# A change to a kernel

A Trainium2 kernel in raw Bass. Each change is traced through the code before it is run; then its result is given, and at the end why.

## The inputs

From the reference program:

~~~python
D_MODEL = 1024
BATCH = 1
SEQ = 2048
DEPTH = 1
CHUNK = 64
N_META = 16
PREFIX_LEN = 128
HEAD_DIM = 64
A_HEADS = 8
A_KV_HEADS = 2
A_GROUP = A_HEADS // A_KV_HEADS
WINDOW = 128
WINDOW_CHUNKS = WINDOW // CHUNK
B_HEADS = 8
Q_BLOCK = 128
D_MIX = (A_HEADS + B_HEADS) * HEAD_DIM
N_BUCKETS = 32
MAX_DISTANCE = 128
N_GROUPS = 4
EXPERTS_PER_GROUP = 8
N_EXPERTS = N_GROUPS * EXPERTS_PER_GROUP
TOP_K_IN_GROUP = 2
D_EXPERT = 512
MOE_BLOCK = 128
LN_EPS = 1e-5
DN_ALPHA = (2 * DEPTH) ** 0.25
DN_BETA = (8 * DEPTH) ** -0.25
N_IN = 2 * A_HEADS * 0 + A_HEADS * HEAD_DIM + 2 * A_KV_HEADS * HEAD_DIM + 3 * B_HEADS * HEAD_DIM + B_HEADS
kernel_name = "hybrid_swa_sink_fox_hmoe_block"
_drawn_inputs = setup_inputs
def setup_inputs(seed: int = 0) -> dict:
    key = jax.random.key(seed)
    ks = jax.random.split(key, 24)
    f32 = jnp.float32
    def nrm(k, shape, scale):
        return jax.random.normal(k, shape, f32) * scale
    return {
        'x': nrm(ks[0], (BATCH, SEQ, D_MODEL), 1.0),
        'meta': nrm(ks[1], (N_META, D_MODEL), 1.0),
        'ln_in_g': 1.0 + nrm(ks[2], (D_MODEL,), 0.02),
        'ln_in_b': nrm(ks[3], (D_MODEL,), 0.02),
        'rel_bias': nrm(ks[4], (N_BUCKETS, A_HEADS), 0.5),
        'w_in': nrm(ks[5], (DEPTH, D_MODEL, N_IN), D_MODEL ** -0.5),
        'b_f': jnp.linspace(1.0, 6.0, B_HEADS, dtype=f32)[None, :] + nrm(ks[6], (DEPTH, B_HEADS), 0.1),
        'sinks': nrm(ks[7], (DEPTH, A_HEADS), 0.5),
        'w_o': nrm(ks[8], (DEPTH, D_MIX, D_MODEL), D_MIX ** -0.5 * DN_BETA),
        'ln1_g': 1.0 + nrm(ks[9], (DEPTH, D_MODEL), 0.02),
        'ln1_b': nrm(ks[10], (DEPTH, D_MODEL), 0.02),
        'w_rg': nrm(ks[11], (DEPTH, D_MODEL, N_GROUPS), D_MODEL ** -0.5),
        'b_rg': nrm(ks[12], (DEPTH, N_GROUPS), 0.01),
        'w_re': nrm(ks[13], (DEPTH, D_MODEL, N_EXPERTS), D_MODEL ** -0.5),
        'b_re': nrm(ks[14], (DEPTH, N_EXPERTS), 0.01),
        'w_e_gate': nrm(ks[15], (DEPTH, N_EXPERTS, D_MODEL, D_EXPERT), D_MODEL ** -0.5),
        'w_e_up': nrm(ks[16], (DEPTH, N_EXPERTS, D_MODEL, D_EXPERT), D_MODEL ** -0.5),
        'w_e_down': nrm(ks[17], (DEPTH, N_EXPERTS, D_EXPERT, D_MODEL), D_EXPERT ** -0.5 * DN_BETA),
        'ln2_g': 1.0 + nrm(ks[18], (DEPTH, D_MODEL), 0.02),
        'ln2_b': nrm(ks[19], (DEPTH, D_MODEL), 0.02),
    }
def setup_inputs(seed=0):
    import zlib
    import numpy as np
    out = dict(_drawn_inputs(seed))
    spreads = {}
    factors = {'meta': 8.022,
     'sinks': 64.0,
     'b_rg': 7.108,
     'b_re': 19.711,
     'ln2_g': 8.469,
     'ln2_b': 8.271}
    for name, (base, spread) in spreads.items():
        noise = np.random.default_rng([zlib.crc32(name.encode()), seed]).standard_normal(out[name].shape)
        drawn = base * np.exp(spread * noise) if base else spread * noise
        out[name] = __import__('jax').numpy.asarray(drawn.astype(out[name].dtype))
    for name, factor in factors.items():
        out[name] = (out[name] * factor).astype(out[name].dtype)
    return out
~~~

## The kernel

This version passes the check below. Parts that the changes do not touch are left out, as marked.

~~~python
import math
from contextlib import ExitStack
import concourse.bass as bass
from concourse import mybir
ALU = mybir.AluOpType
ACT = mybir.ActivationFunctionType
AX = mybir.AxisListType
F32 = mybir.dt.float32
F32R = mybir.dt.float32r
I32 = mybir.dt.int32
U32 = mybir.dt.uint32
P = 128
D = 1024
KT = D // P
SEQ = 2048
META = 16
TOK = SEQ + META
TILES = SEQ // P
HD = 64
A_HEADS = 8
A_KV = 2
B_HEADS = 8
# ... lines 23 to 35 left out
SBT = 512
SBS = SEQ // SBT
CHUNKS = (N_IN - B_HEADS) // P
Q_CHUNKS = [0, 1, 2, 3, 6, 7, 8, 9]
K_CHUNKS = [4, 10, 11, 12, 13]
# ... lines 41 to 52 left out
class Space:
# ... lines 54 to 61 left out
    def sem(self, name):
        self.cleared.append(self.nc.alloc_semaphore(name=f"{self.phase}_{name}"))
        return self.cleared[-1]
    def clear(self):
        if self.cleared:
            self.nc.clear_and_free_semaphores(self.cleared)
            self.nc.all_engine_barrier()
    def pool_dma_sem(self, name):
        return self.sems.enter_context(self.nc.semaphore(f"{self.phase}_{name}"))
# ... lines 71 to 74 left out
WINDOW_QUAD = 4
WINDOW_FIRST = WINDOW_PAD + WINDOW_QUAD * P + META
WINDOW_QUERIES = 3
# ... lines 78 to 81 left out
    tiles, at = {}, 0
# ... lines 83 to 99 left out
    for kv in range(A_KV):
# ... lines 101 to 103 left out
def load_window_queries(sp, t, ahead, n):
    q_raw, slot = window_tiles(ahead)["q_raw"], n % WINDOW_QUERIES
# ... lines 106 to 126 left out
def phase_project(nc, sems, ident, t, gates, ahead):
    with ExitStack() as ctx:
        m = Space(nc, ctx, "proj", sems)
        V_COLS = (1 + 4) * P
        VW = V_COLS + B_HEADS
        GW = 2 * P
# ... lines 133 to 160 left out
        forget, b_forget, one = gates["forget"], gates["b_forget"], gates["one"]
# ... lines 162 to 194 left out
        META_N = 4
# ... lines 196 to 202 left out
        block = ctx.enter_context(nc.Block())
# ... lines 204 to 245 left out
        def _(sp):
            def load_x(n):
                src = t["meta"] if n == META_N else t["x"][0, (n - (n > META_N)) * P:(n - (n > META_N) + 1) * P, :]
                rows = META if n == META_N else P
                wait(sp, normed, n - 1)
                sp.dma_start(xt[0:rows, n % 2], src).then_inc(x_in[n % 2], 16)
            def load_wv(piece):
                wait(sp, w_split, piece - 1)
                ks = slice(2 * piece, 2 * piece + 2)
                dst = w_raw[:, piece % 2, 0:2 * VW].rearrange("p (k n) -> p k n", n=VW)
                src = t["w_in"][0].rearrange("(k p) n -> p k n", p=P)[:, ks]
                sp.dma_start(dst[:, :, 0:P], src[:, :, V_CHUNKS[0] * P:(V_CHUNKS[0] + 1) * P]).then_inc(w_in[piece % 2], 16)
                sp.dma_start(dst[:, :, P:VW], src[:, :, V_CHUNKS[1] * P:N_IN]).then_inc(w_in[piece % 2], 16)
            def load_w(G):
                chunks = CHUNK_GROUPS[G % GROUPS]
                wait(sp, w_split, W_PIECES + G - 1)
                dst = w_raw[:, G % 2].rearrange("p (k n) -> p k n", n=GW)[:, :, 0:len(chunks) * P]
# ... lines 263 to 283 left out
            for sb in range(SBS):
                for i in range(QK):
                    if sb + 1 < SBS and i in NORM_AT:
                        load_x(tile_n(4 * (sb + 1) + NORM_AT[i]))
                    if starts_group(i):
                        G = group_of(sb, i) + 2
# ... lines 290 to 309 left out
        def _(pool):
# ... lines 311 to 326 left out
            def store_chunk(sb, i):
                c, u, slot = QK_CHUNKS[i], ring_of_chunk(sb, i), qk_slot(sb, i)
                if c in Q_CHUNKS:
                    row, first, dst = Q_CHUNKS.index(c) * P, sb * SBT, t["qT"]
                else:
                    row, first, dst = K_CHUNKS.index(c) * P, META + sb * SBT, t["kT"]
                pool.wait_ge(chunk_out, u + 1)
                if sb % 2 == 0:
                    pool.dma_start(dst[row:row + P, first:first + SBT], qk_out[:, slot]).then_inc(qk_stored[slot], 16)
# ... lines 336 to 369 left out
        def _(act):
# ... lines 371 to 435 left out
            for sb in range(SBS):
# ... lines 437 to 439 left out
                for i in range(QK):
# ... lines 441 to 454 left out
                    if ends_group(i):
                        G = group_of(sb, i) + 2
# ... lines 457 to 461 left out
        def _(dve):
# ... lines 463 to 476 left out
            def turn_low(T):
                dve.wait_ge(hT_high, tile_n(T) + 1)
                at = hT_slot(T) * P
                nc.vector.tensor_tensor(hT_lo[:, :, at:at + P], ps_hT[:], hT_hi[:, :, at:at + P].bitcast(F32),
                                        ALU.subtract).then_inc(hT_split, 1)
            def wv_low(piece):
                dve.wait_ge(w_high, piece + 1)
                ks = slice(2 * piece, 2 * piece + 2)
                nc.vector.tensor_tensor(wv_lo[:, ks], w_raw[:, piece % 2, 0:2 * VW].rearrange("p (k n) -> p k n", n=VW),
                                        wv_hi[:, ks].bitcast(F32), ALU.subtract).then_inc(w_split, 1)
            def weights_low(G):
                width = len(CHUNK_GROUPS[G % GROUPS]) * P
                dve.wait_ge(w_high, W_PIECES + G + 1)
                nc.vector.tensor_tensor(w_lo[:, G % 2, :, 0:width],
                                        w_raw[:, G % 2].rearrange("p (k n) -> p k n", n=GW)[:, :, 0:width],
                                        w_hi[:, G % 2, :, 0:width].bitcast(F32), ALU.subtract).then_inc(w_split, 1)
# ... lines 493 to 522 left out
            nc.vector.tensor_tensor(mT[:, :, META:2 * META], ps_hT[:, :, 0:META], mT[:, :, 0:META].bitcast(F32),
                                    ALU.subtract).then_inc(hT_split, 1)
# ... lines 525 to 532 left out
            for sb in range(SBS):
# ... lines 534 to 539 left out
                for i in range(QK):
                    if sb + 1 < SBS and i in NORM_AT:
                        norm(tile_n(4 * (sb + 1) + NORM_AT[i]))
                    if ends_group(i):
                        G = group_of(sb, i) + 2
# ... lines 545 to 571 left out
        def _(pe):
# ... lines 573 to 580 left out
            def value_products(vi, turn_after=None, turned=None):
# ... lines 582 to 585 left out
                for k in range(KT):
                    if vi == 0 and k % 2 == 0:
                        pe.wait_ge(w_split, k // 2 + 1)
                    if T is None:
                        high, low = mT[:, k, 0:META], mT[:, k, META:2 * META]
                    else:
                        at = hT_slot(T) * P
                        high, low = hT_hi[:, k, at:at + P], hT_lo[:, k, at:at + P]
# ... lines 594 to 679 left out
def load_head(sp, t, ahead, h):
    k_raw, q_raw, v_raw = raw_head(ahead)
    row, first = (A_KV + h) * HD, SBT + META
    for i, cols in enumerate((slice(0, first), slice(first, TOK))):
        for half in range(2):
            sp.dma_start(k_raw[half * HD:half * HD + HD, cols], t["kT"][row:row + HD, cols]).then_inc(ahead["k_in"][i], 16)
    row = (A_HEADS + h) * HD
    for i, cols in enumerate((slice(0, SBT), slice(SBT, SEQ))):
        for half in range(2):
            sp.dma_start(q_raw[half * HD:half * HD + HD, cols], t["qT"][row:row + HD, cols]).then_inc(ahead["q_in"][i], 16)
    cols = slice((A_KV + h) * HD, (A_KV + h + 1) * HD)
    sp.dma_start(v_raw[:, 0:TILES], t["v"][META:TOK, cols].rearrange("(b p) d -> p b d", p=P)).then_inc(ahead["v_in"], 16)
    sp.dma_start(v_raw[0:META, TILES], t["v"][0:META, cols]).then_inc(ahead["v_in"], 16)
def phase_window(nc, sems, ident, t, gates, ahead):
    with ExitStack() as ctx:
        m = Space(nc, ctx, "win", sems)
        PREV = META + CHUNK
        SPAN = PREV + P
        PAD = WINDOW_PAD
        QUAD = WINDOW_QUAD
        S_BANKS, T_BANKS = 3, 3
        win = window_tiles(ahead)
        k_raw = m.sb("k_raw", [P, A_KV, PAD + TOK])
        k_first, q_raw, v_prev, v_cur = win["k_first"], win["q_raw"], win["v_prev"], win["v_cur"]
        far, sink, bias, bias0 = win["far"], win["sink"], win["bias"], win["bias0"]
        k_hi = m.sb("k_hi", [P, A_KV, TILES, SPAN], F32R)
        k_lo = m.sb("k_lo", [P, A_KV, TILES, SPAN], F32R)
        q_two = m.sb("q_two", [P, 3, A_HEADS, P], F32R)
# ... lines 708 to 714 left out
        oT = m.sb("oT", [P, A_KV, 4 * P])
        o = m.sb("o", [P, 2, A_HEADS * HD])
        forget, b_forget, one = gates["forget"], gates["b_forget"], gates["one"]
# ... lines 718 to 720 left out
        ps_o = [m.ps(f"ps_o{i}", [P, 4 * P]) for i in range(A_KV)]
# ... lines 722 to 727 left out
        k_high = m.sem("k_high")
        k_split = m.sem("k_split")
        q_in = ahead["win_q_in"]
        v_in = ahead["win_v_in"]
        q_high = m.sem("q_high")
        q_split = m.sem("q_split")
# ... lines 734 to 749 left out
        block = ctx.enter_context(nc.Block())
        LAST = TILES + 3
        def rounds(body):
            for n in range(LAST):
                body(n)
        def is_tile(n):
            return 0 <= n < TILES
        def windows(kv, quad, tensor):
            tiles = slice(QUAD * quad, QUAD * (quad + 1))
            keys = k_first if quad == 0 else k_raw[:]
            raw = keys[:, kv]
            return ((bass.AP(raw.tensor, raw.offset + QUAD * quad * P,
                             [list(raw.ap[0]), [P, QUAD], [1, SPAN - META]]), tensor[:, kv, tiles, META:SPAN]),
                    (keys[:, kv, PAD:PAD + META].unsqueeze(1).to_broadcast([P, QUAD, META]), tensor[:, kv, tiles, 0:META]))
        @block.sync
        def _(sp):
            load_window_keys(sp, t, k_raw, k_in[1])
            for n in range(3, TILES):
                sp.wait_ge(q_split, n - 2)
                load_window_queries(sp, t, ahead, n)
                if n >= WINDOW_VALUES:
                    sp.wait_ge(pv_used, 2 * (n - 3))
                    load_window_values(sp, t, ahead, n)
            sp.wait_ge(fox_zeroed, 1)
            load_head(sp, t, ahead, 0)
# ... lines 775 to 781 stand in the diff
                if n in (TILES // 2, TILES - 1):
# ... lines 783 to 788 stand in the diff
        @block.scalar
        def _(act):
            def keys_high(quad):
                act.wait_ge(k_in[min(quad, 1)], 16 * 2 * A_KV)
                for kv in range(A_KV):
                    for src, dst in windows(kv, quad, k_hi):
                        nc.scalar.activation(dst, src, ACT.Copy).then_inc(k_high, 1)
            def queries_high(n):
                act.wait_ge(q_in[n % WINDOW_QUERIES], 32 * (n // WINDOW_QUERIES + 1))
                wait(act, s_done, 4 * (n - 2))
                nc.scalar.activation(q_two[:, n % 3], q_raw[:, n % WINDOW_QUERIES], ACT.Copy).then_inc(q_high, 1)
# ... lines 800 to 821 left out
            def body(n):
                if n < TILES // QUAD - 1:
                    keys_high(n + 1)
                if n == 3:
                    act.wait_ge(dstep, 1)
                    nc.scalar.activation(fa[:], forget[:], ACT.Abs).then_inc(fstep, 1)
                if n == 4:
                    act.wait_ge(fstep, 1)
                    nc.scalar.activation(fa[:], fa[:], ACT.Exp, scale=-1.0).then_inc(fstep, 1)
                if n == 5:
                    act.wait_ge(fstep, 2)
                    nc.scalar.activation(fa[:], fa[:], ACT.Ln, bias=one[:]).then_inc(fstep, 1)
                for half in range(2):
                    if is_tile(n - 1):
                        exponentials(n - 1, half)
                    if half == 0 and is_tile(n - 3):
                        copy_outputs(n - 3, 1)
                    if is_tile(n - 2):
                        copy_turned(n - 2, half)
                if is_tile(n - 1):
                    sink_exponentials(n - 1)
                if is_tile(n + 2):
                    queries_high(n + 2)
                if is_tile(n - 2):
                    copy_outputs(n - 2, 0)
            rounds(body)
        @block.vector
        def _(dve):
            nc.vector.memset(oT[:], 0.0).then_inc(zeroed, 1)
            def keys_low(quad):
                dve.wait_ge(k_high, 4 * (quad + 1))
                for kv in range(A_KV):
                    for (src, dst), (_, high) in zip(windows(kv, quad, k_lo), windows(kv, quad, k_hi)):
                        nc.vector.tensor_tensor(dst, src, high.bitcast(F32), ALU.subtract).then_inc(k_split, 1)
            def queries_low(n):
                dve.wait_ge(q_high, n + 1)
                nc.vector.tensor_tensor(q_two[HD:P, n % 3], q_raw[HD:P, n % WINDOW_QUERIES], q_two[HD:P, n % 3].bitcast(F32),
                                        ALU.subtract).then_inc(q_split, 1)
# ... lines 860 to 869 left out
            def maxima(n):
# ... lines 871 to 874 left out
                nc.vector.tensor_tensor(gap[:, n % 3], sink[:], top[:, n % 3], ALU.subtract).then_inc(gapped, 1)
# ... lines 876 to 886 left out
                total = ps_o[kv][:].rearrange("p (h d) -> p h d", d=P)[:, :, HD:HD + 1].squeeze(2)
                nc.vector.tensor_tensor(inv[:, n % 3, heads], total, esink[:, n % 3, heads], ALU.add).then_inc(summed, 1)
                dve.wait_ge(summed, 2 * n + kv + 1)
                nc.vector.reciprocal(inv[:, n % 3, heads], inv[:, n % 3, heads]).then_inc(inverse, 1)
                dve.wait_ge(inverse, 2 * n + kv + 1)
                nc.vector.tensor_tensor(o[:, n % 2].rearrange("p (h d) -> p h d", d=HD)[:, heads],
                                        ps_o[kv][:].rearrange("p (h d) -> p h d", d=P)[:, :, 0:HD],
                                        inv[:, n % 3, heads].unsqueeze(2).to_broadcast([P, 4, HD]),
                                        ALU.mult).then_inc(o_ready, 1)
            queries_low(0)
            keys_low(0)
# ... lines 898 to 905 stand in the diff
                    divide(n - 3, 0)
                if is_tile(n):
                    add_bias(n, 2)
                if is_tile(n - 2):
                    copy_turned(n - 2, 0)
                if is_tile(n):
                    add_bias(n, 3)
                    maxima(n)
                if is_tile(n - 3):
# ... lines 915 to 922 stand in the diff
                    dve.wait_ge(dstep, 1)
                    dve.wait_ge(fstep, 1)
                    nc.vector.tensor_scalar(forget[:], forget[:], 0.0, None, ALU.min).then_inc(dstep, 1)
                if n == 6:
                    dve.wait_ge(fstep, 3)
                    dve.wait_ge(dstep, 2)
                    nc.vector.tensor_tensor(forget[:], fa[:], forget[:], ALU.subtract).then_inc(dstep, 1)
                if n == 7:
                    dve.wait_ge(dstep, 3)
                    nc.vector.tensor_tensor_scan(fa[:], one[:].to_broadcast([B_HEADS, TOK]), forget[:], 0.0,
                                                 ALU.mult, ALU.add).then_inc(dstep, 1)
            rounds(body)
        @block.tensor
        def _(pe):
            def scores(n, pair):
                if pair == 0:
                    pe.wait_ge(q_split, n + 1)
                    if n % QUAD == 0:
                        pe.wait_ge(k_split, 4 * (n // QUAD + 1))
                wait(pe, biased, 2 * (4 * n + pair - S_BANKS + 1))
                for j in range(2):
                    h = 2 * pair + j
                    kv = h // (A_HEADS // A_KV)
                    out = ps_s[(4 * n + pair) % S_BANKS][:, j, 0:SPAN]
                    nc.tensor.matmul(out, q_two[:, n % 3, h], k_hi[:, kv, n], start=True, stop=False)
                    done = nc.tensor.matmul(out, q_two[:, n % 3, h], k_lo[:, kv, n], start=False, stop=True)
                done.then_inc(s_done, 1)
            def turn(n, i):
# ... lines 951 to 956 left out
                for j, h in enumerate(range(4 * (i // 2), 4 * (i // 2) + 4)):
# ... lines 958 to 980 left out
            def body(n):
                if is_tile(n):
                    scores(n, 0)
                if is_tile(n - 3):
                    values(n - 3, 1)
                if is_tile(n):
                    scores(n, 1)
                    scores(n, 2)
                if is_tile(n - 3):
                    turn_back(n - 3, 0)
                if is_tile(n - 2):
                    turn(n - 2, 0)
                    turn(n - 2, 1)
                if is_tile(n):
                    scores(n, 3)
                if is_tile(n - 3):
                    turn_back(n - 3, 1)
                if is_tile(n - 2):
                    turn(n - 2, 2)
                    values(n - 2, 0)
                    turn(n - 2, 3)
# ... lines 1002 to 1014 left out
def phase_forget(nc, sems, ident, t, ahead):
    with ExitStack() as ctx:
        m = Space(nc, ctx, "fox", sems)
        GROUPS4 = TILES // 4
        UNITS = B_HEADS * GROUPS4
        BLOCKS = TILES + 1
        MASK = -2.0 ** 100
        R_BANKS, T_BANKS = 3, 4
        P_SLOTS = 6
        LAG = 4
        PIECES = 4
        FIRST = SBT + META
        units = [(h, g) for h in range(B_HEADS) for g in range(GROUPS4)]
# ... lines 1028 to 1038 left out
        back_at = {blocks_before[n + 1] + LAG + 1: n for n in range(UNITS - 1)}
        row_at = [[sum(P * (4 * g + i + 1) + META for i in range(j)) for j in range(5)] for g in range(GROUPS4)]
        k_raw, q_raw, v_raw = raw_head(ahead)
        k_hi = m.sb("k_hi", [P, 2, TOK], F32R)
        k_lo = m.sb("k_lo", [P, 2, TOK], F32R)
        q_two = m.sb("q_two", [P, 2, SEQ], F32R)
        v_two = m.sb("v_two", [P, 2, BLOCKS, 2 * HD], F32R)
# ... lines 1046 to 1069 left out
        k_high = m.sem("k_high")
        q_high = m.sem("q_high")
        v_high = m.sem("v_high")
        k_split = m.sem("k_split")
        q_split = m.sem("q_split")
        v_split = m.sem("v_split")
# ... lines 1076 to 1089 left out
        block = ctx.enter_context(nc.Block())
        K_COLS = [slice(0, FIRST)] + [slice(SBT * i + META, SBT * (i + 1) + META) for i in range(1, PIECES)]
        Q_COLS = [slice(SBT * i, SBT * (i + 1)) for i in range(PIECES)]
        V_ROWS = [slice(0, 8), slice(8, BLOCKS)]
        SPLITS = [("v", 0), ("k", 0), ("q", 0), ("v", 1)] + [(what, i) for i in range(1, PIECES) for what in "kq"]
        def steps():
            SPREAD = 0.7
            for n in range(-1, UNITS):
                events = []
                if n + 1 < UNITS:
                    g = units[n + 1][1]
                    ahead = range(rows_before[n + 1], rows_before[n + 2])
                    rate = SPREAD / len(ahead)
                    events += [(rate * (i + 0.5), "scores", r) for i, r in enumerate(ahead)]
                    for j in range(4):
                        done = sum(len(row_chunks(4 * g + i)) for i in range(j + 1))
                        events.append((rate * (done + 0.4), "tops", 4 * (n + 1) + j))
                        mine = [r for r in range(pieces_before[n + 1], pieces_before[n + 2]) if pieces[r][1] == j]
                        events += [(rate * (done + 0.8) + 0.14 * SPREAD * (i + 0.5) / len(mine), "exp", r)
                                   for i, r in enumerate(mine)]
                if n < 0:
                    events += [(0.5 + 0.01 * i, "split", (0, what, which)) for i, (what, which) in enumerate(SPLITS)
                               if (what, which) not in (("k", 0), ("q", 0))]
                if n >= 0:
                    now = range(blocks_before[n], blocks_before[n + 1])
                    events += [((i + 0.5) / len(now), "block", k) for i, k in enumerate(now)]
                    head, g = units[n]
                    if g in (1, 2) and head + 1 < B_HEADS:
                        mine = SPLITS[4 * (g - 1):4 + 6 * (g - 1)]
                        events += [((i + 0.5) / len(mine), "split", (head + 1, *one)) for i, one in enumerate(mine)]
                for _, what, which in sorted(events, key=lambda event: event[0]):
                    yield what, which
        ring = []
        for what, which in steps():
            if what == "scores":
                ring.append(("row", which))
            elif what == "block" and which in back_at:
                ring.append(("back", back_at[which]))
        ring.append(("back", UNITS - 1))
        ring_of = {use: place for place, use in enumerate(ring)}
        @block.sync
        def _(sp):
            def load_keys(h, cols, i):
                row = (A_KV + h) * HD
                for half in range(2):
                    sp.dma_start(k_raw[half * HD:half * HD + HD, cols], t["kT"][row:row + HD, cols]).then_inc(k_in[i], 16)
            def load_queries(h, cols, i):
                row = (A_HEADS + h) * HD
                for half in range(2):
                    sp.dma_start(q_raw[half * HD:half * HD + HD, cols], t["qT"][row:row + HD, cols]).then_inc(q_in[i], 16)
            def load_values(h):
                cols = slice((A_KV + h) * HD, (A_KV + h + 1) * HD)
                sp.dma_start(v_raw[:, 0:TILES], t["v"][META:TOK, cols].rearrange("(b p) d -> p b d", p=P)).then_inc(v_in, 16)
                sp.dma_start(v_raw[0:META, TILES], t["v"][0:META, cols]).then_inc(v_in, 16)
            sp.dma_start(ncum[:, 0, 0:FIRST], row_broadcast(t["ncum"][0, 0:FIRST], P)).then_inc(cum_first, 16)
            sp.dma_start(ncum[:, 0, FIRST:TOK], row_broadcast(t["ncum"][0, FIRST:TOK], P)).then_inc(cum_in[0], 16)
            for h in range(1, B_HEADS):
                sp.wait_ge(v_split, 2 * h)
                load_values(h)
                sp.wait_ge(k_split, PIECES * h)
                load_keys(h, slice(0, FIRST), 0)
                load_keys(h, slice(FIRST, TOK), 1)
                sp.wait_ge(q_split, PIECES * h)
# ... lines 1153 to 1157 left out
            sp.wait_ge(k_split, PIECES * B_HEADS)
            sp.wait_ge(q_split, PIECES * B_HEADS)
            sp.wait_ge(v_split, 2 * B_HEADS)
            for k in range(KT):
                sp.dma_start(w_piece(ahead, k), t["w_o"][0, k * P:(k + 1) * P, :]).then_inc(ahead["w_in"][k], 16)
            first_rows = units.index((B_HEADS - 1, 0))
            sp.wait_ge(o_stored[first_rows % 2], 16 * (first_rows // 2 + 1))
            sp.dma_start(ahead["o_first"], t["o"][0:P, :]).then_inc(ahead["o_in"], 16)
        @block.gpsimd
        def _(pool):
            nc.gpsimd.memset(future[:], 0.0).then_inc(future_ready, 1)
# ... lines 1169 to 1179 stand in the diff
        def _(act):
            def split_high(h, what, i):
                u = h % 2
                if what == "k":
                    act.wait_ge(k_in[min(i, 1)], 32 * (h + 1))
                    if h >= 2:
                        act.wait_ge(rows_done, rows_before[GROUPS4 * (h - 1)])
                    nc.scalar.activation(k_hi[:, u, K_COLS[i]], k_raw[:, K_COLS[i]], ACT.Copy).then_inc(k_high, 1)
                elif what == "q":
                    act.wait_ge(q_in[min(i, 1)], 32 * (h + 1))
                    if h >= 2:
                        act.wait_ge(rows_done, rows_before[GROUPS4 * (h - 1)])
                    nc.scalar.activation(q_two[:, u, Q_COLS[i]], q_raw[:, Q_COLS[i]], ACT.Copy).then_inc(q_high, 1)
                else:
# ... lines 1194 to 1196 left out
                    nc.scalar.activation(v_two[:, u, V_ROWS[i], 0:HD], v_raw[:, V_ROWS[i]], ACT.Copy).then_inc(v_high, 1)
            def exponential(r):
                n, j, c, key, width = pieces[r]
                g = units[n][1]
# ... lines 1201 to 1222 left out
            for what, which in steps():
                if what == "block":
                    if which in copy_at:
                        copy_output(copy_at[which])
                    probabilities_high(which)
                elif what == "exp":
                    exponential(which)
                elif what == "split":
                    split_high(*which)
            copy_output(UNITS - 1)
        @block.vector
        def _(dve):
            def split_low(h, what, i):
                u = h % 2
                if what == "k":
                    dve.wait_ge(k_high, PIECES * h + i + 1)
                    nc.vector.tensor_tensor(k_lo[:, u, K_COLS[i]], k_raw[:, K_COLS[i]], k_hi[:, u, K_COLS[i]].bitcast(F32),
                                            ALU.subtract).then_inc(k_split, 1)
                elif what == "q":
                    dve.wait_ge(q_high, PIECES * h + i + 1)
                    nc.vector.tensor_tensor(q_two[HD:P, u, Q_COLS[i]], q_raw[HD:P, Q_COLS[i]],
                                            q_two[HD:P, u, Q_COLS[i]].bitcast(F32), ALU.subtract).then_inc(q_split, 1)
                else:
                    dve.wait_ge(v_high, 2 * h + i + 1)
                    nc.vector.tensor_tensor(v_two[:, u, V_ROWS[i], HD:2 * HD], v_raw[:, V_ROWS[i]],
                                            v_two[:, u, V_ROWS[i], 0:HD].bitcast(F32), ALU.subtract).then_inc(v_split, 1)
            def maxima(r):
                n, j, c, key, width = rows[r]
                h, g = units[n]
                if j == 0 and c == 0:
                    if h == 0 and g == 0:
                        dve.wait_ge(cum_first, 16)
                    elif g == (1 if h == 0 else 0):
# ... lines 1256 to 1263 left out
            def tops(which):
                n, j = which // 4, which % 4
                g = units[n][1]
                dve.wait_ge(biased, rows_before[n] + sum(len(row_chunks(4 * g + i)) for i in range(j + 1)))
                nc.vector.tensor_reduce(ntop[:, n % 2, j:j + 1], mx[g][:, j], AX.X, ALU.max, negate=True).then_inc(maxed, 1)
            def probabilities_low(k):
                n, b, keys, skip = blocks[k]
                dve.wait_ge(p_high, k + 1)
                nc.vector.tensor_tensor(p_lo[0:keys, k % P_SLOTS, skip:SBT], ps_t[k % T_BANKS][0:keys, skip:SBT],
                                        p_hi[0:keys, k % P_SLOTS, skip:SBT].bitcast(F32), ALU.subtract).then_inc(p_split, 1)
            def divide(n):
                g = units[n][1]
# ... lines 1276 to 1289 left out
            split_low(0, "k", 0)
            split_low(0, "q", 0)
            dve.wait_ge(cleared, GROUPS4 + 1)
            for what, which in steps():
                if what == "block":
                    if which > 0:
                        probabilities_low(which - 1)
                    if which in back_at:
                        divide(back_at[which])
                elif what == "scores":
# ... lines 1300 to 1306 stand in the diff
        @block.tensor
        def _(pe):
            def score_bank(use):
                place = ring_of[use]
                if place >= R_BANKS:
                    what, which = ring[place - R_BANKS]
                    pe.wait_ge(biased if what == "row" else o_ready, which + 1)
                return ps_r[place % R_BANKS]
            def scores(r):
                n, j, c, key, width = rows[r]
                h, g = units[n]
                i, u = 4 * g + j, h % 2
                if j == 0 and c == 0:
                    pe.wait_ge(k_split, PIECES * h + g + 1)
                    pe.wait_ge(q_split, PIECES * h + g + 1)
# ... lines 1322 to 1324 left out
                nc.tensor.matmul(out, q_two[:, u, queries], k_hi[:, u, keys], start=True, stop=False)
                done = nc.tensor.matmul(out, q_two[:, u, queries], k_lo[:, u, keys], start=False, stop=not last)
# ... lines 1327 to 1330 left out
            def turn(k):
                n, b, keys, skip = blocks[k]
                g = units[n][1]
# ... lines 1334 to 1341 left out
            def values(k):
                n, b, keys, skip = blocks[k]
                h, g = units[n]
                u, slot, out = h % 2, k % P_SLOTS, ps_o[:, skip:SBT]
                if b == TILES:
                    pe.wait_ge(v_split, 2 * (h + 1))
                    wait(pe, oT_out, n)
                pe.wait_ge(p_split, k + 1)
                nc.tensor.matmul(out, v_two[0:keys, u, b], p_hi[0:keys, slot, skip:SBT], start=b == TILES, stop=False)
                nc.tensor.matmul(out, v_two[0:keys, u, b], p_lo[0:keys, slot, skip:SBT], start=False, stop=b == 4 * g + 3
# ... lines 1352 to 1361 left out
            for what, which in steps():
                if what == "block":
                    turn(which)
                    for k in (which - LAG - 1, which - LAG):
# ... lines 1366 to 1381 left out
def choose_group(v, then, logits, left_g, route, s, lo, hi):
    G, E, K = N_GROUPS, PER_GROUP, hi - lo
# ... lines 1384 to 1408 left out
    both = logits["x"][:].rearrange("p x t -> p t x")[:, lo:hi]
    then(v.tensor_tensor(both, route["first_pick"][:, lo:hi], s["second"][:], ALU.add))
def phase_mix(nc, sems, ident, t, logits, route, ahead):
    with ExitStack() as ctx:
# ... lines 1413 to 1469 left out
        block = ctx.enter_context(nc.Block())
# ... lines 1471 to 1478 left out
        def is_tile(n, *numbers):
            return isinstance(n, int) and n in numbers
# ... lines 1481 to 1485 left out
        def _(sp):
# ... lines 1487 to 1507 left out
        def _(pool):
# ... lines 1509 to 1513 left out
            def store(n, slot, use):
                if is_tile(n, TILES - 2, TILES - 1):
                    nc.gpsimd.drain()
                pool.wait_ge(h1_scaled, n + 1)
                pool.dma_start(t["h1"][bass.ds(n * P, P), :], h1[:, slot]).then_inc(h1_stored[slot], 16)
                pool.dma_start(t["acc"][bass.ds(n * P, P), :], scaled_h1[:, slot]).then_inc(acc_stored[slot], 16)
# ... lines 1520 to 1524 left out
        def _(act):
# ... lines 1526 to 1554 left out
            def body(n, slot, use):
                if not is_tile(n, TILES - 1):
                    turned_high(*after(n, slot, use))
                norm(n, slot, use)
                if not is_tile(n, 0):
                    copy_h1T(*before(n, slot, use))
                    scale_h1(*before(n, slot, use))
                if is_tile(n, TILES - 1):
                    copy_h1T(n, slot, use)
                    scale_h1(n, slot, use)
            tiles(act, body)
        @block.vector
        def _(dve):
            def turned_low(n, slot, use):
                dve.wait_ge(oT_high, n + 1)
                nc.vector.tensor_tensor(oT_lo[:, slot], ps_oT[:], oT_hi[:, slot].bitcast(F32), ALU.subtract).then_inc(oT_split, 1)
# ... lines 1571 to 1593 left out
            for k in range(KT):
# ... lines 1595 to 1597 left out
                nc.vector.tensor_tensor(w_lo[:, k], w_piece(ahead, k), w_hi[:, k].bitcast(F32), ALU.subtract).then_inc(w_split, 1)
# ... lines 1599 to 1601 left out
            steps = [0]
            def then(instruction):
                steps[0] += 1
                instruction.then_inc(chose, 1)
                dve.wait_ge(chose, steps[0])
            def body(n, slot, use):
                if not is_tile(n, TILES - 1):
                    turned_low(*after(n, slot, use))
                if not is_tile(n, 0, 1):
                    keep_logits(*before(*before(n, slot, use)))
                if is_tile(n, TILES - 2):
                    dve.wait_ge(logits_ready, MIXED_EARLY)
                    choose_group(nc.vector, then, logits, left_g, route, chosen, 0, MIXED_EARLY)
                if is_tile(n, TILES - 1):
                    choose_experts(nc.vector, then, logits, left_x, route, chosen, 0, MIXED_EARLY)
                residual(n, slot, use)
                norm(n, slot, use)
                if is_tile(n, TILES - 1):
                    keep_logits(*before(n, slot, use))
                    keep_logits(n, slot, use)
            tiles(dve, body)
        @block.tensor
        def _(pe):
# ... lines 1625 to 1662 left out
            def body(n, slot, use):
                if not is_tile(n, 0, TILES - 1):
                    turn_o(*after(n, slot, use))
                if is_tile(n, 0):
                    mix_first(slot)
                    turn_o(*after(n, slot, use))
                    pe.wait_ge(router_in, 64)
                else:
                    mix(n, slot, 0)
                    if not is_tile(n, 1):
                        router(n - 2)
                    mix(n, slot, 1)
                    turn_h1(*before(n, slot, use))
                if is_tile(n, TILES - 1):
                    router(n - 1)
                    turn_h1(n, slot, use)
                    router(n)
# ... lines 1680 to 1685 left out
def phase_route(nc, sems, ident, t, logits, route, fetch):
    with ExitStack() as ctx:
        m = Space(nc, ctx, "route", sems)
        T, G, E, X = TILES, N_GROUPS, PER_GROUP, N_EXPERTS
        left_g = m.sb("left_g", [P, G])
        left_x = m.sb("left_x", [P, X])
        before = m.sb("before", [P, P])
# ... lines 1693 to 1703 left out
        same = m.sb("same", [P, X, T])
# ... lines 1705 to 1744 left out
        block = ctx.enter_context(nc.Block())
        @block.sync
        def _(sp):
            sp.wait_ge(listed, 1)
            first = sp.value_load(route["expert"][0:1, 0:1], min_val=0, max_val=N_EXPERTS - 1)
            for part in range(4):
                ks = slice(part * KT // 4, (part + 1) * KT // 4)
                for j, name in enumerate(("w_e_gate", "w_e_up")):
                    src = t[name][0, bass.ds(first, 1)].squeeze(0).rearrange("(k p) n -> p k n", p=P)
                    sp.dma_start(fetch["w_raw"][:, ks, j], src[:, ks]).then_inc(fetch["gu_in"][part], 16)
            for half in range(2):
                ks = slice(half * DT // 2, (half + 1) * DT // 2)
                src = t["w_e_down"][0, bass.ds(first, 1)].squeeze(0).rearrange("(k p) n -> p k n", p=P)
                sp.dma_start(fetch["d_raw"][:, ks], src[:, ks]).then_inc(fetch["dn_in"][half], 16)
        @block.gpsimd
        def _(pool):
# ... lines 1761 to 1788 left out
        def _(act):
# ... lines 1790 to 1793 left out
        def _(dve):
            steps = [0]
            def then(instruction):
                steps[0] += 1
                instruction.then_inc(step, 1)
                dve.wait_ge(step, steps[0])
# ... lines 1800 to 1809 left out
            v.tensor_tensor(den[:], top[1][:], top[0][:], ALU.subtract).then_inc(to_exp, 1)
            v.tensor_tensor(gcand[:], gl[:], route["top_group"][:].unsqueeze(2).to_broadcast([P, T, G]),
                            ALU.subtract).then_inc(to_exp, 1)
# ... lines 1813 to 1871 left out
        def _(pe):
# ... lines 1873 to 1886 left out
def phase_experts(nc, sems, ident, t, route, fetch):
    with ExitStack() as ctx:
# ... lines 1889 to 1937 left out
        block = ctx.enter_context(nc.Block())
# ... lines 1939 to 1957 left out
        def _(sp):
# ... lines 1959 to 1961 left out
            def fetch_gate_up(b):
                expert, fresh = look_up(b)
                for part in range(4):
                    ks = slice(part * KT // 4, (part + 1) * KT // 4)
                    wait(sp, gu_split, KT * (b - 1) + KT // 4 * (part + 1))
                    for j, name in enumerate(("w_e_gate", "w_e_up")):
                        src = t[name][0, bass.ds(expert, 1)].squeeze(0).rearrange("(k p) n -> p k n", p=P)
                        sp.dma_start(w_raw[:, ks, j], src[:, ks], cond=fresh).then_inc(gu_in[part], 16)
            def fetch_down(b):
                expert, fresh = look_up(b)
                wait(sp, dn_split, DT * b)
                for half in range(2):
                    ks = slice(half * DT // 2, (half + 1) * DT // 2)
                    src = t["w_e_down"][0, bass.ds(expert, 1)].squeeze(0).rearrange("(k p) n -> p k n", p=P)
                    sp.dma_start(d_raw[:, ks], src[:, ks], cond=fresh).then_inc(dn_in[half], 16)
            fetch_gate_up(1)
            def body(b, slot, use):
                if not is_block(b, 0):
                    fetch_down(b)
                fetch_gate_up(b + 2)
            block_pairs(sp, body)
        @block.gpsimd
        def _(pool):
            def touch(which, sem, count):
                wait(pool, sem, count)
                nc.gpsimd.tensor_tensor(tick[:, which:which + 1], still[:], still[:], ALU.add).then_inc(sem, 1)
# ... lines 1988 to 2010 left out
            def body(b, slot, use):
                gather(b + 2, slot, use + 1)
                if not (is_block(b, 0) or is_block(b, 1)):
                    scatter(b - 2, slot, use - 1)
# ... lines 2015 to 2026 left out
        def _(act):
# ... lines 2028 to 2060 left out
            def body(b, slot, use):
                if not is_block(b, 0):
                    if not is_block(b, 1):
                        output(b - 2, slot, use - 1)
                    hidden_high(b - 1)
                    dn_highs(b - 1)
                gu_highs(b + 1, range(0, EARLY))
                swish(b)
                x_high(b + 1, 1 - slot)
                gu_highs(b + 1, range(EARLY, KT))
# ... lines 2071 to 2076 left out
        def _(dve):
# ... lines 2078 to 2087 left out
            def gu_lows(b, ks):
                for k in ks:
                    dve.wait_ge(gu_high, KT * b + k + 1)
                    nc.vector.tensor_tensor(w_lo[:, k], w_raw[:, k].rearrange("p j n -> p (j n)"),
                                            w_hi[:, k].bitcast(F32), ALU.subtract).then_inc(gu_split, 1)
            def dn_lows(b):
                for k in range(DT):
                    dve.wait_ge(dn_high, DT * b + k + 1)
                    nc.vector.tensor_tensor(d_lo[:, k], d_raw[:, k], d_hi[:, k].bitcast(F32),
                                            ALU.subtract).then_inc(dn_split, 1)
            def x_low(b, slot):
                dve.wait_ge(xT_high, b + 1)
                nc.vector.tensor_tensor(xT_lo[:, slot], ps_x[:], xT_hi[:, slot].bitcast(F32), ALU.subtract).then_inc(xT_split, 1)
# ... lines 2101 to 2106 left out
            def hidden_low(b):
                dve.wait_ge(hT_high, b + 1)
                nc.vector.tensor_tensor(hT_lo[:], ps_h[:], hT_hi[:].bitcast(F32), ALU.subtract).then_inc(hT_split, 1)
            def body(b, slot, use):
                pick_index(b + 2, slot, use + 1)
                if not is_block(b, 0):
                    hidden_low(b - 1)
                    dn_lows(b - 1)
                    pick_code(*before(b, slot, use))
                gu_lows(b + 1, range(0, EARLY))
                swish(b)
                x_low(b + 1, 1 - slot)
                gu_lows(b + 1, range(EARLY, KT))
# ... lines 2120 to 2129 left out
        def _(pe):
# ... lines 2131 to 2166 left out
            def body(b, slot, use):
                gate_up(b, slot)
                turn_x(*after(b, slot, use))
                if not is_block(b, 0):
                    down(b - 1)
                turn_hidden(b)
            pairs = block_pairs(pe, body)
            down(2 * pairs - 1)
def phase_combine(nc, sems, t, route):
    with ExitStack() as ctx:
# ... lines 2177 to 2198 left out
        block = ctx.enter_context(nc.Block())
# ... lines 2200 to 2203 left out
        def _(sp):
# ... lines 2205 to 2212 left out
        def _(pool):
            nc.gpsimd.memset(eps[:], EPS).then_inc(eps_ready, 1)
            def store(n, slot, use):
                if n == TILES - 4:
                    nc.gpsimd.drain()
                pool.wait_ge(ready, n + 1)
                pool.dma_start(t["out"][0, n * P:(n + 1) * P, :], out[:, slot]).then_inc(stored[slot], 16)
# ... lines 2220 to 2223 left out
        def _(act):
            act.wait_ge(eps_ready, 1)
            nc.scalar.activation(root_first[:], eps[:], ACT.Sqrt)
            def body(n, slot, use):
                nm = nmean[:, slot:slot + 1]
                act.wait_ge(base_in[slot], 16 * (use + 1))
                wait(act, ready, n - 3)
                nc.scalar.activation(junk[:], base[:, slot], ACT.Copy, scale=-1.0 / D, accum_out=nm).then_inc(averaged, 1)
                act.wait_ge(averaged, n + 1)
                nc.scalar.activation(junk[:], base[:, slot], ACT.Square, bias=nm,
                                     accum_out=ssq[:, slot:slot + 1]).then_inc(squared, 1)
                act.wait_ge(squared, n + 1)
                nc.scalar.activation(std[:, slot:slot + 1], ssq[:, slot:slot + 1], ACT.Sqrt, scale=1.0 / D,
                                     bias=eps[:]).then_inc(rooted, 1)
            tiles(act, body)
        @block.vector
        def _(dve):
            dve.wait_ge(const_in, 32)
            def body(n, slot, use):
                dve.wait_ge(rooted, n + 1)
                nc.vector.reciprocal(rstd[:, slot:slot + 1], std[:, slot:slot + 1]).then_inc(scaled, 1)
                wait(dve, stored[slot], 16 * use)
                nc.vector.scalar_tensor_tensor(out=out[:, slot], in0=base[:, slot], scalar=nmean[:, slot:slot + 1],
                                               in1=gain[:], op0=ALU.add, op1=ALU.mult).then_inc(normed, 1)
                dve.wait_ge(scaled, n + 1)
                dve.wait_ge(normed, n + 1)
                nc.vector.scalar_tensor_tensor(out=out[:, slot], in0=out[:, slot], scalar=rstd[:, slot:slot + 1],
                                               in1=shift[:], op0=ALU.mult, op1=ALU.add).then_inc(ready, 1)
            tiles(dve, body)
def hybrid_block_kernel(nc, t):
    with ExitStack() as ctx:
# ... lines 2255 to 2272 left out
        with ExitStack() as before:
# ... lines 2274 to 2279 left out
            with ExitStack() as early:
                gate_rows = Space(nc, early, "gates", ctx)
                gates = {"forget": gate_rows.sb("forget", [B_HEADS, TOK]), "b_forget": gate_rows.sb("b_forget", [B_HEADS, 1]),
                         "one": gate_rows.sb("one", [B_HEADS, 1])}
                ahead["wide"] = gate_rows.sb("wide", [P, WIDE])
                ahead["win_k_in"] = [gate_rows.pool_dma_sem(f"win_k_in{i}") for i in range(2)]
                ahead["win_q_in"] = [gate_rows.pool_dma_sem(f"win_q_in{i}") for i in range(WINDOW_QUERIES)]
# ... lines 2287 to 2321 left out
~~~

## The check

Each version is built for the chip and then run in the instruction-level simulator with its race detector on. The run must end, and the outputs must be finite and agree with the reference within bounds. A version can fail by a data race, a semaphore race, a deadlock, NaN or inf, wrong values, a read of memory that it has not written, or a refusal by the build. The simulator fills memory that was never written with NaN and refuses most reads of bytes that still belong to an earlier tile. The race detector takes semaphore waits and drains, with what follows from them, as order. Queue order serves between TensorE's matmuls and transposes, except in the row-tile case below; on another engine it does not order a compute instruction's write after an earlier compute instruction's read, whatever the distance. It also counts as data races, when nothing orders them, two engines on one PSUM bank and 32-partition quadrant, reads included; two matmuls from different row tiles of one tiling mode into one bank and quadrant; and two Pool instructions in which different Q7 cores both read or both write the same 16 partitions, the cores being counted from each operand's start partition. A wait on an engine's compute instruction covers its earlier compute instructions. Most reads of SBUF or PSUM bytes last written under another tensor's name are refused, padding included.

## Change 1, to the kernel above

~~~diff
--- before.py
+++ after.py
@@ -775,7 +775,20 @@
         @block.gpsimd
         def _(pool):
             nc.gpsimd.memset(raw_head(ahead)[2][:, TILES], 0.0).then_inc(fox_zeroed, 1)
-            for n in range(TILES):
+            def keys_low(quad):
+                pool.wait_ge(k_high, 4 * (quad + 1))
+                pool.wait_ge(q_split, quad + 1)
+                for kv in range(A_KV):
+                    for i, ((src, dst), (_, high)) in enumerate(zip(windows(kv, quad, k_lo), windows(kv, quad, k_hi))):
+                        pool.wait_ge(k_split, 4 * quad + 2 * kv + i)
+                        nc.gpsimd.tensor_tensor(dst, src, high.bitcast(F32), ALU.subtract).then_inc(k_split, 1)
+            def queries_low(n):
+                pool.wait_ge(q_high, n + 1)
+                pool.wait_ge(q_split, n)
+                pool.wait_ge(k_split, 4 * min(n, TILES // QUAD))
+                nc.gpsimd.tensor_tensor(q_two[HD:P, n % 3], q_raw[HD:P, n % WINDOW_QUERIES], q_two[HD:P, n % 3].bitcast(F32),
+                                        ALU.subtract).then_inc(q_split, 1)
+            def store(n):
                 if n == 8:
                     pool.wait_ge(dstep, 4)
                     pool.dma_start(t["ncum"], fa[:]).then_inc(cum_stored, 16)
@@ -783,6 +796,14 @@
                     nc.gpsimd.drain()
                 pool.wait_ge(o_ready, 2 * (n + 1))
                 pool.dma_start(t["o"][n * P:(n + 1) * P, 0:A_HEADS * HD], o[:, n % 2]).then_inc(o_stored[n % 2], 16)
+            def body(n):
+                if n > 0 and is_tile(n + 1):
+                    queries_low(n + 1)
+                if n < TILES // QUAD - 1:
+                    keys_low(n + 1)
+                if is_tile(n - 3):
+                    store(n - 3)
+            rounds(body)
             pool.wait_ge(cum_stored, 16)
             for i in range(2):
                 pool.wait_ge(o_stored[i], 16 * TILES // 2)
@@ -898,8 +919,8 @@
             def body(n):
                 if is_tile(n):
                     add_bias(n, 0)
-                if is_tile(n + 1):
-                    queries_low(n + 1)
+                if n == 0:
+                    queries_low(1)
                 if is_tile(n):
                     add_bias(n, 1)
                 if is_tile(n - 3):
@@ -915,8 +936,6 @@
                     divide(n - 3, 1)
                 if is_tile(n - 2):
                     copy_turned(n - 2, 1)
-                if n < TILES // QUAD - 1:
-                    keys_low(n + 1)
                 if n == 2:
                     nc.vector.tensor_scalar(forget[:], forget[:], b_forget[:], None, ALU.add).then_inc(dstep, 1)
                 if n == 3:
@@ -1169,11 +1188,40 @@
             pool.wait_ge(future_ready, 1)
             nc.gpsimd.affine_select(out=future[:], in_=future[:], compare_op=ALU.is_ge, fill=MASK, base=0,
                                     pattern=[[-1, P]], channel_multiplier=1).then_inc(future_ready, 1)
-            for n, (h, g) in enumerate(units):
+            latest = {}
+            def split_low(h, what, i):
+                u = h % 2
+                for sem, count in latest.items():
+                    pool.wait_ge({"k": k_split, "q": q_split, "v": v_split}[sem], count)
+                latest.clear()
+                latest[what] = (2 if what == "v" else PIECES) * h + i + 1
+                if what == "k":
+                    pool.wait_ge(k_high, PIECES * h + i + 1)
+                    pool.wait_ge(k_split, PIECES * h + i)
+                    nc.gpsimd.tensor_tensor(k_lo[:, u, K_COLS[i]], k_raw[:, K_COLS[i]], k_hi[:, u, K_COLS[i]].bitcast(F32),
+                                            ALU.subtract).then_inc(k_split, 1)
+                elif what == "q":
+                    pool.wait_ge(q_high, PIECES * h + i + 1)
+                    pool.wait_ge(q_split, PIECES * h + i)
+                    nc.gpsimd.tensor_tensor(q_two[HD:P, u, Q_COLS[i]], q_raw[HD:P, Q_COLS[i]],
+                                            q_two[HD:P, u, Q_COLS[i]].bitcast(F32), ALU.subtract).then_inc(q_split, 1)
+                else:
+                    pool.wait_ge(v_high, 2 * h + i + 1)
+                    pool.wait_ge(v_split, 2 * h + i)
+                    nc.gpsimd.tensor_tensor(v_two[:, u, V_ROWS[i], HD:2 * HD], v_raw[:, V_ROWS[i]],
+                                            v_two[:, u, V_ROWS[i], 0:HD].bitcast(F32), ALU.subtract).then_inc(v_split, 1)
+            def store(n):
+                h, g = units[n]
                 pool.wait_ge(o_ready, n + 1)
                 cols = slice((A_HEADS + h) * HD, (A_HEADS + h + 1) * HD)
                 pool.dma_start(t["o"][g * SBT:(g + 1) * SBT, cols].rearrange("(j p) d -> p j d", p=P), o[:, n % 2]
                                ).then_inc(o_stored[n % 2], 16)
+            for what, which in steps():
+                if what == "split" and which[0] > 0:
+                    split_low(*which)
+                elif what == "block" and which in back_at:
+                    store(back_at[which])
+            store(UNITS - 1)
             for i in range(2):
                 pool.wait_ge(o_stored[i], 16 * UNITS // 2)
         @block.scalar
@@ -1300,7 +1348,7 @@
                     maxima(which)
                 elif what == "tops":
                     tops(which)
-                elif what == "split":
+                elif what == "split" and which[0] == 0:
                     split_low(*which)
             probabilities_low(len(blocks) - 1)
             divide(UNITS - 1)
~~~

### Trace

1. The hunks, in order.
 - Window Pool: adds `keys_low`, `queries_low` and `store`, and replaces the store loop with `rounds(body)`. Touches k_lo, q_two, k_split, q_split, o, o_stored.
 - Window DVE body: only `queries_low(1)` stays, at n == 0.
 - Window DVE body: `keys_low(n + 1)` is removed.
 - Forget Pool: adds `split_low` with `latest`; stores now follow `steps()`. Touches k_lo, q_two, v_two, k_split, q_split, v_split, o.
 - Forget DVE: splits only for head 0.

2. Operand legality. The new Pool operands are k_raw, k_hi, k_lo, q_raw, q_two, v_raw and v_two, with the same patterns DVE had. They are SBUF tiles and DMA targets; none is a `ps_` tile. The Trainium skill (PSUM) forbids GpSimd only PSUM. Each pair of inputs and its output start at the same partition, 0 or 64. The Trainium skill does not say how Pool writes a float32r result; no printed line refuses it, so a small doubt stays.

3. Counts in the window. DVE does `queries_low(0)` and `keys_low(0)`: q_split 1, k_split 4. In body 0 `queries_low(1)` gives q_split 2.
 - Pool body(0): `keys_low(1)` needs k_high 8, q_split 2 and k_split 4, 5, 6, 7 in turn, ending at 8.
 - Body(1): `queries_low(2)` needs q_high 3, q_split 2, k_split 8 and gives 3; `keys_low(2)` needs q_split 3, k_split 8 to 11.
 - Body(2): query 3, then quad 3, ending at k_split 16.
 - Body(3): query 4 needs `4 * min(4, 4)` = 16.
 - Body(14): query 15 gives q_split 16. Stores run for n = 3 to 18, tiles 0 to 15.
 DVE's increments are all met before Pool's first one on each semaphore, so no threshold can be reached by two mixtures of increments.

4. Q7 cores: `keys_low` starts at partition 0 and `queries_low` at 64, so partition 64 belongs to core 4 in one and core 0 in the other. Can neighbours collide? The Trainium skill (GPSIMD) warns that consecutive Pool instructions are no barrier between cores. Each query waits for `k_split` of all earlier key pieces (8, 12, 16), and each `keys_low(quad)` waits for `q_split` quad + 1, the query just issued. The opening memset starts at 0, like `keys_low(1)`; the wait on k_split 8 covers it before the first query. Both directions are closed.

5. Deadlock in the window: Pool now puts stores between queries. Take body(8): query 9 needs q_high 10, which ACT issues at the end of its body 7, after the exponentials of tile 6 and `copy_outputs(4, 1)`. The latter needs `values(4, 1)` in PE body 7, after `scores(7, 0)`, which needs q_split 8 from Pool body(6). Pool body(7) ends with `store(4)`, needing o_ready 10 from DVE body 7 and `turn_back(4, 1)` in PE body 7, after `scores(7, 3)`; again q_split 8. Nothing needs body(8) early. `store(8)` also needs dstep 4, set in DVE body 7. SP's reload of query n needs q_split n - 2, from Pool body n - 4, earlier still. No cycle.

6. Waits DVE lost. The old `queries_low(n + 1)` waited on q_high n + 2. Did that order `gap[:, n % 3]` after ACT's reads of tile n - 3? Now: `add_bias(n)` adds the bias to the scores of tile n; its wait line is left out, but those scores exist only after PE `scores(n)`, which waits q_split n + 1; Pool's query n waited q_high n + 1, issued in ACT body n - 2 after `sink_exponentials(n - 3)`. A wait on a compute instruction covers the earlier compute instructions of that engine, so slot n % 3 is free. The same chain reaches esink of tile n - 3 before `divide(n - 3, 0)`. For rounds 16 to 18 the old code ran no query wait either.

7. Reuse of window tiles. q_two slot n % 3 is rewritten by ACT after s_done 4(n - 2), which follows PE's wait on the split of n - 3, so Pool's reads and writes are covered. q_raw is reloaded only after that split. k_lo is written once per quad and PE waits `k_split` 4(n // 4 + 1) first.

8. Forget counts. Head 0: DVE does k0 and q0 up front, the others in the n = -1 steps, so k_split 4, q_split 4, v_split 2. Head 1: unit (0, 1) gives `SPLITS[0:4]` = v0, k0, q0, v1; unit (0, 2) gives `SPLITS[4:10]`. Pool waits v_split 2, k_split 4, q_split 4, then 3, 5, 5 and so on. Head 7 ends at 32, 32 and 16, the counts SP waits for before loading w_o.

9. Cores in forget: q starts at 64, k and v at 0. `latest` holds the one preceding split, and every split waits for it before issuing. The first split, v0, starts at 0, as `affine_select` does. The next waits on v_split, covering both. The last q split is covered by Pool's final `o_ready` wait, which follows PE's `q_split` wait.

10. Deadlock in forget: Pool, ACT, DVE and PE all walk the same `steps()`. `store(back_at[which])` sits at the block where DVE does `divide` of that unit, whose inputs come from earlier events or that block. PE first needs head h + 1 for scores in unit (h, 3), after the splits in (h, 1) and (h, 2). The final `store(31)` matches `divide(UNITS - 1)`. No cycle.

11. Did the DVE increment on q_split also cover DVE's reads of ncum before SP reloads it (lines 1153 to 1157 left out)? q3 of head h - 1 falls at 5.5/6 = 0.917 of unit (h - 2, 2); the scores of (h - 2, 3) end by 0.7 and its exponentials by about 0.83. ACT's exponentials consume the tops DVE forms after those maxima, then issue q3's q_high, on which Pool waits. The order still reaches SP, provided the unseen exponential wait is on `maxed`, as its use of ntop requires.

12. Slot reuse in forget: k_hi, q_two and v_two of slot h % 2 are rewritten by ACT only after data loaded behind `v_split`, `k_split` and `q_split`, now Pool's own increments. Pool's writes follow ACT's q_high, k_high and v_high, which carry the rows_done waits for k and q; the one for v is left out but unchanged.

13. Weighing. The riskiest new access is the partition-64 `queries_low` beside partition-0 `keys_low`, and its counterpart in `split_low`; the k_split, q_split and `latest` waits close it. Lost DVE waits are replaced through PE and ACT. What remains is unseen lines and float32r on Pool. The forecast is a pass.

Verdict before the run: it passes the check (chance of passing: 84 in 100).

### Result

The version passed the check. It also gave the right result on a Trainium2 chip.

## Why change 1 passed

A near version failed with a data race:

~~~text
RaceCondition: Serialization hazard (Pool instruction with Q7 core 4 reading SBUF partitions 64-79 then Pool instruction with Q7 core 0 reading SBUF partitions 64-79): the earlier instruction is Pool instruction #131 and engine Pool is only synchronized with Pool instructions through #125 when the current instruction issues; two Q7 cores both reading, or both writing, the same 16 SBUF partitions at the same time can corrupt data and hang the Pool engine (seen on trn2 hardware). Make the Pool engine wait for the earlier instruction's completion before it issues the current one.
Earlier instruction:
[cut]
~~~

From that version to this one:

~~~diff
--- before.py
+++ after.py
@@ -778,11 +778,13 @@
             def keys_low(quad):
                 pool.wait_ge(k_high, 4 * (quad + 1))
-                pool.wait_ge(k_split, 4 * quad)
+                pool.wait_ge(q_split, quad + 1)
                 for kv in range(A_KV):
-                    for (src, dst), (_, high) in zip(windows(kv, quad, k_lo), windows(kv, quad, k_hi)):
+                    for i, ((src, dst), (_, high)) in enumerate(zip(windows(kv, quad, k_lo), windows(kv, quad, k_hi))):
+                        pool.wait_ge(k_split, 4 * quad + 2 * kv + i)
                         nc.gpsimd.tensor_tensor(dst, src, high.bitcast(F32), ALU.subtract).then_inc(k_split, 1)
             def queries_low(n):
                 pool.wait_ge(q_high, n + 1)
                 pool.wait_ge(q_split, n)
+                pool.wait_ge(k_split, 4 * min(n, TILES // QUAD))
                 nc.gpsimd.tensor_tensor(q_two[HD:P, n % 3], q_raw[HD:P, n % WINDOW_QUERIES], q_two[HD:P, n % 3].bitcast(F32),
                                         ALU.subtract).then_inc(q_split, 1)
@@ -1187,6 +1189,11 @@
             nc.gpsimd.affine_select(out=future[:], in_=future[:], compare_op=ALU.is_ge, fill=MASK, base=0,
                                     pattern=[[-1, P]], channel_multiplier=1).then_inc(future_ready, 1)
+            latest = {}
             def split_low(h, what, i):
                 u = h % 2
+                for sem, count in latest.items():
+                    pool.wait_ge({"k": k_split, "q": q_split, "v": v_split}[sem], count)
+                latest.clear()
+                latest[what] = (2 if what == "v" else PIECES) * h + i + 1
                 if what == "k":
                     pool.wait_ge(k_high, PIECES * h + i + 1)
~~~

The move could most easily have broken where Pool alternates operands that start at partition 0 and at partition 64. In the window, `keys_low` works on all partitions from 0, while `queries_low` works on `HD:P`. Cores are counted from the operand's start, so partitions 64-79 belong to core 4 in the first and core 0 in the second.

The near version's message names exactly that pair of cores, core 4 reading and then core 0 reading partitions 64-79, with Pool synchronized only through #125 when the earlier instruction is #131. A key subtraction followed by a query subtraction is the likely pair. There `queries_low` waited only on `q_high` and `q_split`, which say nothing about Pool's last key pieces. In forget the near `split_low` likewise lacked a wait for the preceding split of another kind.

Here `pool.wait_ge(k_split, 4 * min(n, TILES // QUAD))` makes query 2 wait for 8, query 3 for 12 and later queries for 16: every key piece issued so far. The reverse order is held by `pool.wait_ge(q_split, quad + 1)`, and forget by the `latest` loop. The rule comes from the message; the GPSIMD skill page agrees that consecutive Pool instructions are no barrier between cores.

The trace in hindsight. The forecast was right. Step 4 decided it, with step 9 for forget; its waits of 8, 12 and 16 recount correctly, as do step 3's q_split and k_split values and step 8's ends of 32, 32 and 16. Steps 6, 11 and 12 rested partly on left-out lines: the wait in `add_bias`, the exponential's wait and the v branch of `split_high`. Step 2 left open the float32r result on Pool; the build, the simulator and the chip run settle it for these operands. The pass also settles those lost-wait doubts for the checker; the correct chip result supports them without proving an order.

To carry over. When elementwise work moves to Pool, list the Pool instructions whose operands start at different partitions, and wherever different Q7 cores both read or both write the same 16 partitions, check that a wait, an explicit drain or what follows from them orders the two, in both directions.
